# A change to a kernel

A Trainium2 kernel in raw Bass. Each change is traced through the code before it is run; then its result is given, and at the end why.

## The inputs

From the reference program:

~~~python
D_MODEL = 1024
BATCH = 1
SEQ = 256
DEPTH = 2
DEC_BATCH = 8
DEC_SEQ = 8
PAST_LEN = 2048
PAGE_SIZE = 128
D_MIX = 2 * D_MODEL
HG_WIDTH = D_MIX // 2
HG_KDIM = 128
HG_HEADS = HG_WIDTH // HG_KDIM
HG_VDIM = HG_WIDTH // HG_HEADS
HG_CHUNK = 32
LB_FLOOR = 1e-30
M_DINNER = D_MIX - HG_WIDTH
M_HEADDIM = 64
M_HEADS = M_DINNER // M_HEADDIM
M_DSTATE = 128
M_GROUPS = 2
CONV_W = 4
CONV_DIM = M_DINNER + 2 * M_GROUPS * M_DSTATE
M_CHUNK = 64
DT_MIN = 0.001
DT_MAX = 0.1
D_FF = 2816
EPS = 1e-6
PROJ_SIZES = (HG_HEADS * HG_KDIM, HG_HEADS * HG_KDIM, HG_HEADS * HG_VDIM, HG_HEADS * HG_VDIM, M_DINNER, CONV_DIM, M_HEADS)
D_PROJ = sum(PROJ_SIZES)
PROJ_SPLITS = tuple(int(s) for s in np.cumsum(PROJ_SIZES)[:-1])
kernel_name = "hymba_hgrn2_mamba2_macaron_step"
_drawn_inputs = setup_inputs
def setup_inputs(seed: int = 0) -> dict:
    key = jax.random.key(seed)
    ks = jax.random.split(key, 24)
    f32 = jnp.float32
    def nrm(k, shape, fan):
        return jax.random.normal(k, shape, f32) * (fan ** -0.5)
    def gauss(k, shape, s=1.0):
        return jax.random.normal(k, shape, f32) * s
    dt = jnp.exp(jax.random.uniform(ks[9], (DEPTH, M_HEADS), f32) * (math.log(DT_MAX) - math.log(DT_MIN)) + math.log(DT_MIN))
    return {
        "x_prompt": gauss(ks[0], (BATCH, SEQ, D_MODEL)),
        "x_sample": gauss(ks[1], (DEC_BATCH, DEC_SEQ, D_MODEL)),
        "state_hgrn": gauss(ks[2], (DEPTH, DEC_BATCH, HG_HEADS, HG_KDIM, HG_VDIM), 0.5),
        "state_ssm": gauss(ks[3], (DEPTH, DEC_BATCH, M_HEADS, M_HEADDIM, M_DSTATE), 0.5),
        "state_conv": gauss(ks[4], (DEPTH, DEC_BATCH, CONV_W - 1, CONV_DIM)),
        "w_in": nrm(ks[5], (DEPTH, D_MODEL, D_PROJ), D_MODEL),
        "hg_lb_logits": gauss(ks[6], (DEPTH, HG_HEADS * HG_KDIM)),
        "conv_w": nrm(ks[7], (DEPTH, CONV_W, CONV_DIM), CONV_W),
        "conv_b": gauss(ks[8], (DEPTH, CONV_DIM), 0.02),
        "dt_bias": dt + jnp.log(-jnp.expm1(-dt)),
        "a_log": jnp.log(jax.random.uniform(ks[10], (DEPTH, M_HEADS), f32, minval=1.0, maxval=16.0)),
        "d_skip": 1.0 + gauss(ks[11], (DEPTH, M_HEADS), 0.1),
        "hg_norm_w": 1.0 + gauss(ks[12], (DEPTH, HG_WIDTH), 0.05),
        "ssm_norm_w": 1.0 + gauss(ks[13], (DEPTH, M_DINNER), 0.05),
        "w_out": nrm(ks[14], (DEPTH, D_MIX, D_MODEL), D_MIX),
        "ffn1_w_gate": nrm(ks[15], (DEPTH, D_MODEL, D_FF), D_MODEL),
        "ffn1_w_up": nrm(ks[16], (DEPTH, D_MODEL, D_FF), D_MODEL),
        "ffn1_w_down": nrm(ks[17], (DEPTH, D_FF, D_MODEL), D_FF),
        "ffn2_w_gate": nrm(ks[18], (DEPTH, D_MODEL, D_FF), D_MODEL),
        "ffn2_w_up": nrm(ks[19], (DEPTH, D_MODEL, D_FF), D_MODEL),
        "ffn2_w_down": nrm(ks[20], (DEPTH, D_FF, D_MODEL), D_FF),
        "norm_gain": 1.0 + gauss(ks[21], (DEPTH, 6, D_MODEL), 0.05),
    }
def setup_inputs(seed=0):
    import zlib
    import numpy as np
    out = dict(_drawn_inputs(seed))
    spreads = {}
    factors = {}
    for name, (base, spread) in spreads.items():
        noise = np.random.default_rng([zlib.crc32(name.encode()), seed]).standard_normal(out[name].shape)
        drawn = base * np.exp(spread * noise) if base else spread * noise
        out[name] = __import__('jax').numpy.asarray(drawn.astype(out[name].dtype))
    for name, factor in factors.items():
        out[name] = (out[name] * factor).astype(out[name].dtype)
    return out
~~~

## The kernel

This version passes the check below. Parts that the changes do not touch are left out, as marked.

~~~python
from contextlib import ExitStack
import concourse.bass as bass
from concourse import mybir
F32 = mybir.dt.float32
F32R = mybir.dt.float32r
I32 = mybir.dt.int32
U8 = mybir.dt.uint8
ACT = mybir.ActivationFunctionType
ALU = mybir.AluOpType
ds = bass.ds
P = 128
LAYERS = 2
D = 1024
DT_ = D // P
SEQ = 256
NB, SL = 8, 8
NS = NB * SL
T = SEQ + NS
FF = 2816
FT = FF // P
KD = 128
HH_ = 8
HG = 4
MH, HD = 16, 64
PAIRS = MH // 2
CT = 12
# ... lines 27 to 29 left out
XBW = PADP + NB * PADS
# ... lines 31 to 34 left out
LB_FLOOR = 1e-30
QSCALE = KD ** -0.5
UNIT = 2048
# ... lines 38 to 43 left out
UNITS = U_DOWN2 + FT // 2
# ... lines 45 to 49 left out
C_GAIN, C_HGN, C_SSN, C_CB, C_CW, C_LBF, C_OML, C_DSK, C_DTB, C_A, C_END = (
    0, 48, 56, 64, 76, 124, 132, 140, 148, 164, 180)
NROW_A = 84
PROWC_AT = 128
# ... lines 54 to 57 left out
SPLIT_AT = (0, 8, 12)
# ... lines 59 to 61 left out
    def __init__(self, ctx, nc, name, per_layer, before=0):
        self.sem = ctx.enter_context(nc.semaphore(name))
        self.per_layer, self.before = per_layer, before
    def after(self, l, n):
        return l * self.per_layer + (n + self.before)
# ... lines 67 to 69 left out
def build(nc, a, o, ctx):
# ... lines 71 to 78 left out
        return nc.alloc_sbuf_tensor_at(name, shape, dtype, offset=at), (at + n + 31) // 32 * 32
# ... lines 80 to 82 left out
    XH, at = place("XH", [P, DT_, T], F32R, at)
    at_xl = at
    XL, at = place("XL", [P, DT_, T], F32R, at)
    at_hh = at
    HH, at = place("HH", [P, FT, T], F32R, at)
    at_hl = at
    HL, at = place("HL", [P, FT, T], F32R, at)
    RAW, at = place("RAW", [P, 2, UNIT], F32, at)
    WH, at = place("WH", [P, 2, UNIT], F32R, at)
    WL, at = place("WL", [P, 2, UNIT], F32R, at)
    IDENT, at = place("IDENT", [P, P], F32, at)
# ... lines 94 to 102 left out
    PALL, at = place("PALL", [P, LAYERS, C_END], F32, at)
    PAR, at = place("PAR", [P, C_END], F32, at)
# ... lines 105 to 109 left out
    DTR, _ = place("DTR", [P, T], F32, at_cumt)
    RINV, at = place("RINV", [P, T], F32, at)
    WDT, at = place("WDT", [P, DT_, 32], F32, at)
# ... lines 113 to 119 left out
    XROW, e = place("XROW", [P, 3, D], F32, arena)
# ... lines 121 to 123 left out
    LBW, ep = place("LBW", [P, 8, 8], F32, ep)
# ... lines 125 to 130 left out
    IBK, e = place("IBK", [NS, NB], I32, e)
    FB, e = place("FB", [NS, 2, NB], F32, e)
    MS, e = place("MS", [P, DT_, T], F32, arena)
    SQ, e = place("SQ", [P, DT_, T], F32, e)
# ... lines 135 to 139 left out
    YROW, _ = place("YROW", [P, 3, D], F32, at_sg)
# ... lines 141 to 144 left out
    PRE1, _ = place("PRE1", [P, HG, T], F32, at_hh + 8 * T * 4)
    KF1, _ = place("KF1", [P, HG, T], F32, at_hh + 12 * T * 4)
    QF1, _ = place("QF1", [P, HG, T], F32, at_hl + 8 * T * 4)
    VF1, _ = place("VF1", [P, HG, T], F32, at_hl + 12 * T * 4)
    GO1, _ = place("GO1", [P, HG, T], F32, at_hl + 4 * T * 4)
# ... lines 150 to 152 left out
    SQO, _ = place("SQO", [P, HG, T], F32, at_w)
    FS, _ = place("FS", [P, HG, T], F32, at_w)
    RTO, _ = place("RTO", [P, T], F32, at_w + HG * T * 4)
    QM, _ = place("QM", [P, 2, HG, P], F32, e)
    VF0, e = place("VF0", [P, HG, T], F32, e)
    PROJ = ((PRE0, KF0, QF0, VF0, GO0), (PRE1, KF1, QF1, VF1, GO1))
    at_apr = e
    APR, e = place("APR", [P, 2, HG, P], F32, e)
    ASM, e = place("ASM", [NS, HG, NS], F32, e)
# ... lines 162 to 164 left out
    VM, e = place("VM", [NS, NB // 2, KD], F32, e)
# ... lines 166 to 175 left out
    ACC0, _ = place("ACC0", [P, 4, XBW], F32, at_acc)
# ... lines 177 to 183 left out
    Z, _ = place("Z", [P, PAIRS, T], F32, at_hl + 8 * T * 4)
# ... lines 185 to 191 left out
    CS, _ = place("CS", [P, CT, 27], F32, at_ktok)
# ... lines 193 to 200 left out
    BMK, eco = place("BMK", [NS, NB // 2, P], F32, eco)
# ... lines 202 to 205 left out
    ST, _ = place("ST", [P, 2, 2, 2, P], F32, ebt)
    STS, e7 = place("STS", [NS, 2, 2, NS], F32, e6)
# ... lines 208 to 215 left out
    SQS, _ = place("SQS", [P, PAIRS, T], F32, at_xb)
    PS = ctx.enter_context(nc.psum_tensor("PS", [P, 8, 512], F32))
    def gain(l, i, k):
        return PALL[:, l, C_GAIN + 8 * i + k:C_GAIN + 8 * i + k + 1]
    def col(c):
        return PAR[:, c:c + 1]
    def sig(name, per_layer=0, before=0):
        return Signal(ctx, nc, name, per_layer, before)
    consts_done = sig("consts_done")
    iota_done = sig("iota_done")
# ... lines 226 to 232 stand in the diff
    const_step = sig("const_step")
    raw_landed = (sig("raw_landed0", 16 * UNITS // 2), sig("raw_landed1", 16 * UNITS // 2))
    hi_ready = sig("hi_ready", UNITS)
    lo_ready = sig("lo_ready", UNITS, 2)
    unit_done = sig("unit_done", UNITS, 2)
    par_ready = sig("par_ready", 1)
    presq_ready = sig("presq_ready", 24)
    bank_done = sig("bank_done", 3 * (DT_ - 1))
    postsq_ready = sig("postsq_ready", 3 * DT_)
    sqsum_ready = sig("sqsum_ready", 3 * (DT_ - 2))
    stat_ready = sig("stat_ready", 6)
# ... lines 244 to 247 left out
    xh_ready = sig("xh_ready", 20)
    xl_ready = sig("xl_ready", 20)
# ... lines 250 to 276 left out
    hs_in = tuple(sig(f"hs_in{s}", 2 * 16 * n) for s, n in enumerate(SLOT_HEADS))
    hs_stored = tuple(sig(f"hs_stored{s}", 2 * 16 * n, 16) for s, n in enumerate(SLOT_HEADS))
# ... lines 279 to 298 left out
    ah_ready = sig("ah_ready", 8)
    al_ready = sig("al_ready", 8)
# ... lines 301 to 335 left out
    ms_in = tuple(sig(f"ms_in{s}", 16 * n) for s, n in enumerate((3, 3, 2)))
    ms_stored = tuple(sig(f"ms_stored{s}", 16 * n, 16) for s, n in enumerate((3, 3, 2)))
# ... lines 338 to 362 left out
    y_stored = sig("y_stored")
    block = ctx.enter_context(nc.Block())
    def unit(u0, i=None, step=2):
        if i is None:
            return u0 % 2, u0, u0 // 2
# ... lines 368 to 375 stand in the diff
            src = w[ds(l, 1), :, ds(c0, 256)].rearrange("o (k p) c -> p (o k) c", p=P)
            sp.dma_start(RAW[:, slot, :].rearrange("p (k c) -> p k c", c=256), src).then_inc(raw_landed[slot].sem, 16)
        def fetch_rows(l, w, u, r0):
            slot, n, _ = u
            sp.wait_ge(lo_ready.sem, lo_ready.after(l, n) + (1 - 2))
            src = w[ds(l, 1), ds(r0, 256), :].rearrange("o (k p) c -> p (o k) c", p=P)
            sp.dma_start(RAW[:, slot, :].rearrange("p (k c) -> p k c", c=D), src).then_inc(raw_landed[slot].sem, 16)
# ... lines 383 to 390 left out
        def ssm_state_in(l, i):
            sp.wait_ge(ms_stored[i % 3].sem, ms_stored[i % 3].after(l, i // 3 * 16))
            sp.dma_start(SIN[i % 3][:],
                         a["state_ssm"][ds(l, 1), :, 2 * i:2 * i + 2].rearrange("o b h p n -> (h p) (o b) n")
                         ).then_inc(ms_in[i % 3].sem, 16)
        def ssm_states_out(l, i):
            sp.wait_ge(spn_ready.sem, spn_ready.after(l, i + 1))
            sp.dma_start(o["ssm_prompt"][ds(l, 1), 0, 2 * i:2 * i + 2].rearrange("o h p n -> (o h p) n"),
                         SP[:, i % 2, :]).then_inc(sp_stored[i % 2].sem, 16)
            sp.wait_ge(ssm_new.sem, ssm_new.after(l, i + 1))
            sp.dma_start(o["ssm_sample"][ds(l, 1), :, 2 * i:2 * i + 2].rearrange("o b h p n -> (h p) (o b) n"),
                         SIN[i % 3][:]).then_inc(ms_stored[i % 3].sem, 16)
        for l in range(LAYERS):
            ffn(l, U_UP1, U_DOWN1, "ffn1_w_gate", "ffn1_w_up", "ffn1_w_down")
            for g in range(2):
                for c, c0 in enumerate((COL_F, COL_Q, COL_V, COL_GO)):
# ... lines 407 to 412 left out
            for s in hs_stored:
                sp.wait_ge(s.sem, s.after(l, s.per_layer))
# ... lines 415 to 418 left out
            sp.wait_ge(xc_ready.sem, xc_ready.after(l, 2))
# ... lines 420 to 430 left out
        for c in range(4):
            d = slice(2 * P * c, 2 * P * c + 2 * P)
            sp.wait_ge(yout_ready.sem, 2 * c + 2)
            sp.dma_start(o["y_prompt"][0, :, d].rearrange("(n p) d -> p n d", p=P), YROW[:, 0:2, d]).then_inc(y_stored.sem, 16)
            sp.dma_start(o["y_sample"].rearrange("b t d -> (b t) d")[:, d], YROW[0:NS, 2, d]).then_inc(y_stored.sem, 16)
        sp.wait_ge(y_stored.sem, 128)
    @block.gpsimd
    def _(pool):
        nc.gpsimd.iota(IT[:], pattern=[[1, P]], base=0, channel_multiplier=0).then_inc(iota_done.sem, 1)
# ... lines 440 to 445 stand in the diff
            pool.wait_ge(dsel_ready.sem, j - 1)
            nc.gpsimd.tensor_tensor(DSEL[:], DSEL[:], IDENT[:, 32 * j:32 * j + MH], ALU.add).then_inc(dsel_ready.sem, 1)
        def blocked(src, n):
            return (src.rearrange("p (o v) -> p o v", o=1).broadcast_to([NS, NB // 2, n]),
                    BLK4[:].rearrange("p (b o) -> p b o", o=1).broadcast_to([NS, NB // 2, n]))
# ... lines 451 to 459 left out
        def hgrn(l, g):
            if g == 0:
                pool.wait_ge(unit_done.sem, unit_done.after(l, U_IN + 1))
# ... lines 463 to 469 left out
            for h in range(HG):
# ... lines 471 to 475 left out
                nc.gpsimd.tensor_tensor(VM[:], *blocked(VTOK[0:NS, 2, h * KD:(h + 1) * KD], KD),
# ... lines 477 to 487 left out
        def blocked_keys(g):
            nc.gpsimd.tensor_tensor(
                BMK[:], BTOK[0:NS, 2, g * P:(g + 1) * P].rearrange("p (o v) -> p o v", o=1).broadcast_to([NS, NB // 2, P]),
                BLK4[:].rearrange("p (b o) -> p b o", o=1).broadcast_to([NS, NB // 2, P]), ALU.mult).then_inc(bmk_ready.sem, 1)
        def mamba(l):
# ... lines 493 to 510 left out
            for j, n in enumerate(TURNS):
# ... lines 512 to 553 left out
    def _(act):
        def copy(out, in_, scale=1.0):
            return nc.scalar.activation(out, in_, ACT.Copy, scale=scale)
        def split_hi(l, u):
            slot, n, k = u
            act.wait_ge(raw_landed[slot].sem, raw_landed[slot].after(l, k * 16 + 16))
            act.wait_ge(unit_done.sem, unit_done.after(l, n) + (1 - 2))
            copy(WH[:, slot, :], RAW[:, slot, :]).then_inc(hi_ready.sem, 1)
        def ahead(u):
            return u[0], u[1] + 2, u[2] + 1
        with nc.allow_non_contiguous_dma("small parameter rows"):
            r = 0
            for name, n in (("norm_gain", 48), ("hg_norm_w", 8), ("ssm_norm_w", 8), ("conv_b", 12),
                            ("hg_lb_logits", 8)):
                src = a[name]
                if name == "norm_gain":
                    src = src.rearrange("l g d -> l (g d)")
                act.dma_start(PROWA[r:r + n, :, :], src.rearrange("l (r p) -> r l p", p=P)).then_inc(params_in.sem, 16)
                r += n
# ... lines 573 to 578 stand in the diff
            act.wait_ge(s.sem, 16)
        for n in (0, 2):
            t0, tn = TILES[n]
# ... lines 582 to 592 stand in the diff
            act.wait_ge(stat_ready.sem, stat_ready.after(l, n))
            nc.scalar.activation(to, ps, ACT.Ln, bias=EPST[:], scale=1.0 / D).then_inc(root_ready.sem, 1)
            act.wait_ge(root_ready.sem, root_ready.after(l, n))
            nc.scalar.activation(RINV[:], RINV[:], ACT.Exp, scale=-0.5).then_inc(rinv_ready.sem, 1)
        def pre_norm(l, i):
            to, ready = (HH, ah_ready) if i == 1 else (XH, xh_ready)
            for n, k in enumerate(ENTRY):
                x_of(l, i, n)
                copy(to[:, k], X[:, k], gain(l, 2 * i, k)).then_inc(ready.sem, 1)
# ... lines 602 to 607 stand in the diff
                    if c == 1:
                        split_hi(l, ahead(unit(U_IN)))
                    act.wait_ge(xn_ready.sem, xn_ready.after(l, 2 * c + 2))
                    copy(XH[:, 2 * c:2 * c + 2], XN[:, 2 * c:2 * c + 2]).then_inc(xh_ready.sem, 1)
        def post_norm(l, i, last_unit):
            nc.scalar.preload_act_table_set("natural_log_exp_and_others")
            for m in range(DT_):
                if m < DT_ - 1:
                    act.wait_ge(bank_done.sem, bank_done.after(l, 7 * i + m + 1))
                else:
                    act.wait_ge(unit_done.sem, unit_done.after(l, last_unit + 1))
                nc.scalar.activation(SQ[:, m], PS[:, m, 0:T], ACT.Square).then_inc(postsq_ready.sem, 1)
            inverse_root(l, 2 * i + 2, RINV[:].rearrange("p (b t) -> p b t", b=2), PS[:, 0:2, T:T + HALF_T])
        def ffn(l, f, up, down):
            def pair(j, par, gate, up_):
                act.wait_ge(unit_done.sem, unit_done.after(l, gate[1]) + 1)
                split_hi(l, ahead(gate))
                act.wait_ge(gr_ready.sem, gr_ready.after(l, j) + 1)
                nc.scalar.activation(SG[:, par], SG[:, par], ACT.Silu).then_inc(sg_ready.sem, 1)
                split_hi(l, ahead(up_))
                act.wait_ge(h_ready.sem, h_ready.after(l, j) + 1)
                copy(HH[:, ds(j * 2 - 22 * f, 2), :], HF[:, par]).then_inc(hh_ready.sem, 1)
# ... lines 630 to 632 left out
            act.wait_ge(unit_done.sem, unit_done.after(l, up + 20) + 1)
            split_hi(l, unit(up + 22))
            act.wait_ge(gr_ready.sem, gr_ready.after(l, 11 * f + 11))
            nc.scalar.activation(SG[:, 0], SG[:, 0], ACT.Silu).then_inc(sg_ready.sem, 1)
            split_hi(l, unit(up + 23))
            act.wait_ge(h_ready.sem, h_ready.after(l, 11 * f + 11))
            copy(HH[:, 20:22, :], HF[:, 0]).then_inc(hh_ready.sem, 1)
            with act.Fori(0, 4) as i:
                split_hi(l, unit(down + 2, i))
                split_hi(l, unit(down + 3, i))
            split_hi(l, unit(down + 10))
            if f == 0:
                split_hi(l, unit(down + 11))
            elif l + 1 < LAYERS:
                split_hi(l + 1, unit(0))
        def hgrn_state_in(l, g, h):
            s = h % 3
            act.wait_ge(hs_stored[s].sem, hs_stored[s].after(l, 16 * (g * SLOT_HEADS[s] + h // 3)))
            act.dma_start(HSIN[g][s][:],
                          a["state_hgrn"][ds(l, 1), :, ds(g * 4 + h, 1)].rearrange("o b h k v -> k (o b h) v")
                          ).then_inc(hs_in[s].sem, 16)
        def projected(l, g, c):
            u = unit(U_IN + 8 * g + c)
            act.wait_ge(unit_done.sem, unit_done.after(l, u[1]) + 1)
            if g == 0 and c:
                split_hi(l, ahead(u))
# ... lines 659 to 678 left out
            if g:
                split_hi(l, ahead(u))
        def conv_input(l, j):
            u = unit(U_IN + 16 + j)
            act.wait_ge(unit_done.sem, unit_done.after(l, u[1]) + 1)
# ... lines 684 to 688 left out
            split_hi(l, ahead(u))
        def values(l, g):
            for j, n in enumerate(TURNS):
# ... lines 692 to 709 left out
        def gate(l, j):
            u = unit(U_IN + 22 + j)
            act.wait_ge(unit_done.sem, unit_done.after(l, u[1]) + 1)
            b = 4 if j == 1 else 6
            nc.scalar.activation(Z[:, 2 * j:2 * j + 2, :], PS[:, b:b + 2, 0:T], ACT.Silu).then_inc(z_ready.sem, 1)
            split_hi(l, ahead(u))
        def hgrn(l, g):
# ... lines 717 to 760 left out
            nc.scalar.activation(RTO[:], RTO[:], ACT.Exp, scale=-0.5).then_inc(orinv_ready.sem, 1)
# ... lines 762 to 769 left out
            copy(HH[:, 4 * g:4 * g + 4, :], SQO[:]).then_inc(ohh_ready.sem, 1)
# ... lines 771 to 773 left out
        def softplus(l):
            nc.scalar.preload_act_table_set("natural_log_exp_and_others")
            for f in range(2):
                for r, n in ROWS:
                    if f == 0:
                        act.wait_ge(dt_step.sem, dt_step.after(l, 4))
                        nc.scalar.activation(DTW[r, 2, n], DTW[r, 1, n], ACT.Exp).then_inc(dt_exp.sem, 1)
# ... lines 781 to 783 left out
        def mamba(l):
# ... lines 785 to 788 left out
            for k, (r, n) in enumerate(ROWS):
                nc.scalar.activation(REM[r, n], PS[r, 1, 0:48].rearrange("p (n h) -> p n h", h=MH)[:, n], ACT.Exp).then_inc(rem_ready.sem, 1)
            nc.scalar.activation(REM[:, 3], PS[:, 1, 48:64], ACT.Exp).then_inc(rem_ready.sem, 1)
            nc.scalar.activation(ECX[:], PS[:, 1, 80:144].rearrange("p (n c) -> p n c", c=32)[:, :, 0:MH], ACT.Exp).then_inc(ecx_ready.sem, 1)
# ... lines 793 to 804 left out
            act.dma_start(o["conv_prompt"][ds(l, 1), 0].rearrange("o j c -> (o j) c"), CO[0:3, :]).then_inc(co_stored.sem, 16)
            act.dma_start(o["conv_sample"][ds(l, 1)].rearrange("o b j c -> (o b j) c"), CO[3:27, :]).then_inc(co_stored.sem, 16)
            def decays(i):
# ... lines 808 to 815 left out
                for h in range(2):
                    r = slice(HD * h, HD * h + HD)
                    nc.scalar.activation(DEC[r, i % 2], PS[r, 4 + h, SEQ + SL - 1:T:SL], ACT.Exp).then_inc(e_ready.sem, 1)
# ... lines 819 to 827 left out
            act.wait_ge(unit_done.sem, unit_done.after(l, last_gate[1]) + 1)
# ... lines 829 to 835 left out
            for i in range(PAIRS):
# ... lines 837 to 851 left out
                if i == 1:
                    split_hi(l, ahead(last_gate))
            nc.scalar.preload_act_table_set("natural_log_exp_and_others")
# ... lines 855 to 857 left out
            split_hi(l, unit(U_OUT + 2))
            split_hi(l, unit(U_OUT + 3))
            split_hi(l, unit(U_OUT + 4))
# ... lines 861 to 865 left out
            nc.scalar.activation(SQS[:, 0:2], SQS[:, 0:2], ACT.Exp, scale=-0.5).then_inc(srinv_ready.sem, 1)
            act.wait_ge(co_stored.sem, co_stored.after(l, 32))
            for c in range(4):
                act.wait_ge(ysn_ready.sem, ysn_ready.after(l, 2 * c + 2))
                copy(HH[:, 8 + 2 * c:10 + 2 * c, :], Z[:, 2 * c:2 * c + 2]).then_inc(yh_ready.sem, 1)
# ... lines 871 to 873 left out
            for i in range(5, 9):
                split_hi(l, unit(U_OUT + i))
        for l in range(LAYERS):
            act.dma_start(WDT[:, :, 0:MH], a["w_in"][ds(l, 1), :, COL_DT:COL_DT + MH].rearrange("o (k p) h -> p (o k) h", p=P)
# ... lines 878 to 881 left out
            act.dma_start(CROW[:], a["state_conv"][ds(l, 1)].rearrange("o b j (q c) -> (o b j q) c", q=4)).then_inc(crow_in.sem, 16)
# ... lines 883 to 894 left out
        for c in range(4):
# ... lines 896 to 898 left out
            copy(YROW[0:NS, 2, d], PS[0:NS, 2 * c + 1, 0:2 * P]).then_inc(yout_ready.sem, 1)
    @block.vector
    def _(dve):
        V = nc.vector
        def split_lo(l, u):
            slot, n, _ = u
            dve.wait_ge(hi_ready.sem, hi_ready.after(l, n) + 1)
            V.tensor_tensor(WL[:, slot, :], RAW[:, slot, :], WH[:, slot, :].bitcast(F32), ALU.subtract).then_inc(lo_ready.sem, 1)
# ... lines 907 to 915 left out
        V.memset(ONES[:], 1.0).then_inc(const_step.sem, 1)
        V.memset(EPST[:], EPS).then_inc(const_step.sem, 1)
        V.memset(TRI8P[:], 0.0).then_inc(tri8p_step.sem, 1)
        dve.wait_ge(iota_done.sem, 3)
        V.tensor_tensor(IX[:], IT[:], IS[:], ALU.bitwise_xor).then_inc(const_step.sem, 1)
        V.tensor_tensor(FIT[:], IT[:], IS[:], ALU.subtract).then_inc(const_step.sem, 1)
        dve.wait_ge(const_step.sem, 4)
        V.tensor_copy(FIX[:], IX[:]).then_inc(const_step.sem, 1)
        V.tensor_scalar(IDENT[:], FIT[:], 0.0, None, ALU.is_equal).then_inc(const_step.sem, 1)
        V.tensor_scalar(TRI[:], FIT[:], 0.0, None, ALU.is_ge).then_inc(const_step.sem, 1)
        V.tensor_scalar(USTR[:], FIT[:], 0.0, None, ALU.is_lt).then_inc(const_step.sem, 1)
        dve.wait_ge(const_step.sem, 8)
        V.scalar_tensor_tensor(TRI8[:], FIX[0:NS, 0:NS], 8.0, TRI[0:NS, 0:NS], ALU.is_lt, ALU.mult).then_inc(const_step.sem, 1)
        V.scalar_tensor_tensor(USTR8[:], FIX[0:NS, 0:NS], 8.0, USTR[0:NS, 0:NS], ALU.is_lt, ALU.mult).then_inc(const_step.sem, 1)
        V.tensor_tensor(FIT[:], FIX[:], TRI[:], ALU.mult).then_inc(const_step.sem, 1)
        dve.wait_ge(const_step.sem, 11)
# ... lines 932 to 934 left out
        for i in range(8):
            V.tensor_scalar(FGE[:, i], FIT[:], float(1 << i), None, ALU.is_ge).then_inc(const_step.sem, 1)
        dve.wait_ge(const_step.sem, 19)
        V.tensor_copy(MASK[:, 0], IDENT[:]).then_inc(const_step.sem, 1)
        V.tensor_tensor(MASK[:, 1:8], FGE[:, 0:7], FGE[:, 1:8], ALU.subtract).then_inc(const_step.sem, 1)
        V.tensor_scalar(FB[:, 0], IBK[:], 0.0, None, ALU.is_ge).then_inc(const_step.sem, 1)
        V.tensor_scalar(FB[:, 1], IBK[:], float(SL), None, ALU.is_ge).then_inc(const_step.sem, 1)
        for h in range(HG):
            V.tensor_scalar(SEL[:, h], IS[:], 32.0 * h, None, ALU.is_equal).then_inc(const_step.sem, 1)
        dve.wait_ge(const_step.sem, 23 + HG)
        for h in range(2):
            r, c = slice(32 * h, 32 * h + 32), slice(4 * h, 4 * h + 4)
            V.tensor_tensor(BLK4[r], FB[r, 0, c], FB[r, 1, c], ALU.subtract).then_inc((const_step, consts_done)[h].sem, 1)
# ... lines 948 to 950 left out
                      PS[:, 2:4, :].rearrange("p b (k t) -> p (b k) t", t=P)[:, :, 0:tn]).then_inc(x_ready.sem, 1)
        dve.wait_ge(params_turned.sem, 1)
        pa = PS[:, 6, 0:2 * NROW_A].rearrange("p (l c) -> p l c", l=2)
        V.tensor_copy(PALL[:, :, 0:C_CW], pa[:, :, 0:C_CW]).then_inc(params_done.sem, 1)
        V.tensor_copy(LBW[:, 0:2], pa[:, :, C_CW:NROW_A]).then_inc(params_done.sem, 1)
# ... lines 956 to 989 stand in the diff
                dve.wait_ge(xh_ready.sem, xh_ready.after(l, SPLIT_AT[1] + c + 1))
                V.tensor_tensor(XL[:, 2 * c:2 * c + 2], XN[:, 2 * c:2 * c + 2], XH[:, 2 * c:2 * c + 2].bitcast(F32),
                                ALU.subtract).then_inc(xl_ready.sem, 1)
            for k in range(DT_):
                V.scalar_tensor_tensor(XN[:, k], X[:, k], gain(l, 2, k), RINV[:], ALU.mult, ALU.mult).then_inc(xn_ready.sem, 1)
# ... lines 995 to 1000 left out
        def low_gained(l, i, n):
            k = ENTRY[n]
            if i == 1:
                dve.wait_ge(ah_ready.sem, ah_ready.after(l, n + 1))
            else:
                dve.wait_ge(xh_ready.sem, xh_ready.after(l, SPLIT_AT[i] + n + 1))
            hi, lo = (HH, HL) if i == 1 else (XH, XL)
            V.scalar_tensor_tensor(lo[:, k], X[:, k], gain(l, 2 * i, k), hi[:, k].bitcast(F32), ALU.mult, ALU.subtract
                                   ).then_inc((al_ready if i == 1 else xl_ready).sem, 1)
        def post_norm(l, i, last_unit):
            for m in range(1, DT_ - 1):
                dve.wait_ge(postsq_ready.sem, postsq_ready.after(l, 8 * i + m + 1))
                if m > 1:
                    dve.wait_ge(sqsum_ready.sem, sqsum_ready.after(l, 6 * i + m - 1))
                V.tensor_tensor(SQ[:, 0], SQ[:, 0], SQ[:, m], ALU.add).then_inc(sqsum_ready.sem, 1)
            dve.wait_ge(rinv_ready.sem, rinv_ready.after(l, 2 * i + 2))
            j = (1, 2, 0)[i]
            low = (lambda n: None) if i == 2 and l + 1 == LAYERS else (lambda n: low_gained(l + (i == 2), j, n))
# ... lines 1019 to 1024 stand in the diff
                dve.wait_ge(scaled_ready.sem, scaled_ready.after(l, 8 * i + n + 1))
                V.tensor_tensor(X[:, k], X[:, k], MS[:, k], ALU.add).then_inc(x_ready.sem, 1)
            scale(0)
            for n in range(DT_):
                if n + 1 < DT_:
                    scale(n + 1)
                add(n)
                if n:
                    low(n - 1)
            low(DT_ - 1)
# ... lines 1035 to 1038 left out
        def ffn(l, f, up, down):
            def pair(j, par, hl, gate, up_):
                dve.wait_ge(rinv_ready.sem, rinv_ready.after(l, 4 * f + 1))
                dve.wait_ge(unit_done.sem, unit_done.after(l, gate[1]) + 1)
# ... lines 1043 to 1047 left out
                dve.wait_ge(unit_done.sem, unit_done.after(l, up_[1]) + 1)
# ... lines 1049 to 1051 left out
                V.tensor_tensor(HL[:, hl, :], HF[:, par], HH[:, hl, :].bitcast(F32), ALU.subtract).then_inc(hl_ready.sem, 1)
            with dve.Fori(0, 5) as i:
                for s in range(2):
                    pair(i * 2 + (11 * f + s), s, ds(i * 4 + 2 * s, 2), unit(up + 2 * s, i, 4), unit(up + 2 * s + 1, i, 4))
# ... lines 1056 to 1072 left out
        def pick(l, g, i):
# ... lines 1074 to 1077 left out
            if i < 4:
                q = V.copy_predicated(ASM[:], MASK[0:NS, i:i + 1, 0:NS].broadcast_to([NS, HG, NS]),
                                      PS[0:NS, b + 2, 0:HG * NS].rearrange("p (h t) -> p h t", t=NS))
            q.then_inc(picked.sem, 1)
        def decays(l, g):
            pre, kf = PROJ[g][0:2]
            dve.wait_ge(fsig_ready.sem, fsig_ready.after(l, g * 4 + 2))
            for h in range(HG):
                w = [col(g * 4 + (b + h)) for b in (C_OML, C_LBF)]
                V.tensor_scalar(pre[:, h], pre[:, h], w[0], w[1], ALU.mult, ALU.add).then_inc(fk_ready.sem, 1)
                V.tensor_scalar(kf[:, h], kf[:, h], w[0], None, ALU.mult).then_inc(fk_ready.sem, 1)
        def older_tap(l, q, j):
            for c in range(4):
# ... lines 1091 to 1096 left out
                V.scalar_tensor_tensor(acc, XB[:, k, j:j + CVW], col(C_CW + CT * j + k), acc, ALU.mult, ALU.add).then_inc(tap_ready.sem, 1)
# ... lines 1098 to 1107 left out
        def hgrn(l, g):
            PRE, KF, QF, _, GO = PROJ[g]
# ... lines 1110 to 1115 left out
            for i, m in enumerate(LEVELS, 1):
                w1, w2 = halves(W[:, i % 2], m)
                k1, _ = halves(KF[:], m)
                _, q2 = halves(QF[:], m)
                s1, _ = halves(SUF[:], m)
# ... lines 1121 to 1146 left out
            for h in range(HG):
# ... lines 1148 to 1155 left out
                V.tensor_tensor(s, s, PS[:, 4:6, :], ALU.add).then_inc(snew_ready.sem, 1)
# ... lines 1157 to 1174 left out
            V.tensor_tensor(HL[:, c, :], SQO[:], HH[:, c, :].bitcast(F32), ALU.subtract).then_inc(ohl_ready.sem, 1)
# ... lines 1176 to 1182 left out
        def dt_first(l):
            dve.wait_ge(dturn_ready.sem, dturn_ready.after(l, 1))
            for r, n in ROWS:
                V.tensor_tensor(DTW[r, 0, n], PS[r, 0, T:T + 48].rearrange("p (n h) -> p n h", h=MH)[:, n],
                                PAR[r, C_DTB:C_DTB + MH].rearrange("p (o h) -> p o h", o=1).broadcast_to([r.stop, n.stop - n.start, MH]),
                                ALU.add).then_inc(dt_step.sem, 1)
# ... lines 1189 to 1191 left out
        def dt_rest(l):
# ... lines 1193 to 1197 left out
            step(2, lambda r, n: V.tensor_scalar(DTW[r, 1, n], DTW[r, 2, n], 1.0, -1.0, ALU.add, ALU.add))
            step(3, lambda r, n: V.tensor_scalar(DTW[r, 4, n], DTW[r, 1, n], 1e-30, None, ALU.max))
            step(4, lambda r, n: V.reciprocal(DTW[r, 4, n], DTW[r, 4, n]))
            step(5, lambda r, n: V.tensor_tensor(DTW[r, 3, n], DTW[r, 3, n], DTW[r, 4, n], ALU.mult))
            step(6, lambda r, n: V.scalar_tensor_tensor(DTW[r, 3, n], DTW[r, 1, n], 0.0, DTW[r, 3, n], ALU.is_equal, ALU.add))
            step(7, lambda r, n: V.tensor_tensor(DTW[r, 3, n], DTW[r, 3, n], DTW[r, 2, n], ALU.mult))
            step(8, lambda r, n: V.scalar_tensor_tensor(DTT[r, n], DTW[r, 0, n], 0.0, DTW[r, 3, n], ALU.max, ALU.add))
            step(9, lambda r, n: V.tensor_tensor(
                AT[r, n], DTT[r, n],
                PAR[r, C_A:C_A + MH].rearrange("p (o h) -> p o h", o=1).broadcast_to([r.stop, n.stop - n.start, MH]), ALU.mult))
        def spans(l, i):
# ... lines 1209 to 1213 left out
            for n, (t0, tn) in enumerate(TILES):
                for h in range(2):
                    q = V.tensor_scalar(ST[:, i % 2, n, h] if n < 2 else STS[:, i % 2, h], PS[0:tn, 4 + h, t0:t0 + tn],
                                        CUMS[0:tn, n, 2 * i + h:2 * i + h + 1], 0.0, ALU.subtract, ALU.min)
                if n:
                    q.then_inc(span_ready.sem, 1)
        def mamba(l):
# ... lines 1221 to 1225 left out
            for j, n in enumerate(TURNS):
# ... lines 1227 to 1233 left out
            for j, n in enumerate(TURNS):
# ... lines 1235 to 1241 left out
            def weigh(i):
# ... lines 1243 to 1248 left out
                V.tensor_tensor(s, s, GM[0:NS, 2, g:g + 1, 0:NS].broadcast_to([NS, 2, NS]), ALU.mult).then_inc(st_ready.sem, 1)
            weigh(0)
            for i in range(PAIRS):
# ... lines 1252 to 1256 left out
                V.tensor_tensor(s, s, PS[:, 2:4, :], ALU.add).then_inc(ssm_new.sem, 1)
# ... lines 1258 to 1262 left out
                V.scalar_tensor_tensor(XC[:, i], XC[:, i], col(C_DSK + i), PS[:, 0, 0:T], ALU.mult, ALU.add).then_inc(ydone.sem, 1)
# ... lines 1264 to 1267 left out
            for g in range(2):
                dve.wait_ge(sqs_ready.sem, sqs_ready.after(l, g + 1))
                s = SQS[:, 4 * g:4 * g + 2]
                V.tensor_tensor(s, s, SQS[:, 4 * g + 2:4 * g + 4], ALU.add).then_inc(sqssum_ready.sem, 1)
            for g in range(2):
                dve.wait_ge(sqssum_ready.sem, sqssum_ready.after(l, g + 1))
                V.tensor_tensor(SQS[:, 4 * g], SQS[:, 4 * g], SQS[:, 4 * g + 1], ALU.add).then_inc(sqssum_ready.sem, 1)
# ... lines 1275 to 1278 left out
            for k in range(PAIRS):
                V.scalar_tensor_tensor(Z[:, k], Z[:, k], col(C_SSN + k), SQS[:, k // 4], ALU.mult, ALU.mult).then_inc(ysn_ready.sem, 1)
            for c in range(4):
                dve.wait_ge(yh_ready.sem, yh_ready.after(l, c + 1))
                V.tensor_tensor(HL[:, 8 + 2 * c:10 + 2 * c, :], Z[:, 2 * c:2 * c + 2], HH[:, 8 + 2 * c:10 + 2 * c, :].bitcast(F32),
                                ALU.subtract).then_inc(yl_ready.sem, 1)
# ... lines 1285 to 1297 stand in the diff
            for c in range(8):
                if c == 1:
                    first_projected(l)
                if c == 2:
                    u = unit(U_IN + 2)
                    dve.wait_ge(unit_done.sem, unit_done.after(l, u[1]) + 1)
# ... lines 1304 to 1315 left out
                    first_weighted(l, 0)
            for g in range(2):
                hgrn(l, g)
            mamba(l)
            post_norm(l, 1, U_OUT + 7)
            ffn(l, 1, U_UP2, U_DOWN2)
# ... lines 1322 to 1330 stand in the diff
            q.then_inc(x_turned.sem, 1)
        pe.wait_ge(params_in.sem, 16 * 9)
        for l in range(LAYERS):
            pe.transpose(PS[:, 6, l * NROW_A:(l + 1) * NROW_A], PROWA[:, l, :], IDENT[0:NROW_A, 0:NROW_A])
            pe.transpose(PS[:, 7, l * 48:(l + 1) * 48], PROWB[:, l, :], IDENT[0:48, 0:48])
# ... lines 1336 to 1341 stand in the diff
            wh, wl = WH[:, slot, c:c + P], WL[:, slot, c:c + P]
            pe.matmul(out, wh, hi, start=first, stop=False)
            pe.matmul(out, wh, lo, start=False, stop=False)
            return pe.matmul(out, wl, hi, start=False, stop=last_)
        def by_columns(l, u, banks, hi=XH, lo=XL):
            slot, n, _ = u
            pe.wait_ge(lo_ready.sem, lo_ready.after(l, n) + 1)
            for s, b in enumerate(banks):
                for k in range(DT_):
                    q = dense(PS[:, b, 0:T], slot, k * 256 + s * P, hi[:, k], lo[:, k], k == 0, k == DT_ - 1)
            q.then_inc(unit_done.sem, 1)
# ... lines 1353 to 1368 stand in the diff
            for k in range(DT_):
                q = dense(PS[:, bank, 0:T], slot, k * 256 + s * P, XH[:, k], XL[:, k], k == 0, k == DT_ - 1)
            if s:
                q.then_inc(unit_done.sem, 1)
        def by_rows(l, u, k, first=False):
            slot, n, _ = u
            pe.wait_ge(lo_ready.sem, lo_ready.after(l, n) + 1)
            for kk in range(2):
                hi, lo = ((HH[:, k + kk, :], HL[:, k + kk, :]) if isinstance(k, int) else
                          (HH[:, ds(k + kk, 1), :].rearrange("p o t -> p (o t)"), HL[:, ds(k + kk, 1), :].rearrange("p o t -> p (o t)")))
                for m in range(DT_):
                    q = dense(PS[:, m, 0:T], slot, kk * D + m * P, hi, lo, first and kk == 0, False)
            q.then_inc(unit_done.sem, 1)
        def by_rows_last(l, u, k):
            slot, n, _ = u
            pe.wait_ge(lo_ready.sem, lo_ready.after(l, n) + 1)
            for m in range(DT_):
                for kk in range(2):
# ... lines 1387 to 1392 stand in the diff
                else:
                    pe.wait_ge(postsq_ready.sem, postsq_ready.after(l, 8 * i + 8))
# ... lines 1395 to 1400 stand in the diff
            with pe.Fori(0, 5) as i:
                pe.wait_ge(h_ready.sem, h_ready.after(l, i * 2 + (11 * f + 1)) + (1 - 2))
                by_columns(l, unit(up + 2, i, 4), (4, 5))
                pe.wait_ge(root_ready.sem, root_ready.after(l, 4 * f + 1))
                by_columns(l, unit(up + 3, i, 4), (6, 7))
# ... lines 1406 to 1410 left out
            slot, n, _ = unit(down)
            pe.wait_ge(lo_ready.sem, lo_ready.after(l, n) + 1)
            for m in (4, 5, 6, 7, 0, 1, 2, 3):
                if m == 0:
                    pe.wait_ge(h_ready.sem, h_ready.after(l, 11 * f + 11))
                for kk in range(2):
                    q = dense(PS[:, m, 0:T], slot, kk * D + m * P, HH[:, kk, :], HL[:, kk, :], kk == 0, False)
            q.then_inc(unit_done.sem, 1)
# ... lines 1419 to 1426 left out
        def scores(l, g, i):
            b = 3 * (i % 2)
            lhs, rhs = (PROJ[g][1][:], PROJ[g][2][:]) if i == 0 else (W[:, i % 2], W[:, i % 2])
            for n, (t0, tn) in enumerate(TILES if i < 4 else TILES[:2]):
# ... lines 1431 to 1434 left out
        def turn(src, n, bank, sem):
            t0, tn = TILES[n]
            for h in range(HG):
                q = pe.transpose(PS[0:tn, bank, h * KD:(h + 1) * KD], src[:, h, t0:t0 + tn], IDENT[:])
            q.then_inc(sem.sem, 1)
        def first_heads(l):
            for c in range(8):
                if c == 3:
                    pe.wait_ge(xl_ready.sem, xl_ready.after(l, SPLIT_AT[2]))
# ... lines 1444 to 1446 left out
                    for n, (t0, tn) in enumerate(TILES):
# ... lines 1448 to 1458 left out
                elif c < 3:
                    by_columns(l, unit(U_IN + c), (2 * c, 2 * c + 1), HH, HL)
                else:
                    by_columns(l, unit(U_IN + c), (2 * (c % 4), 2 * (c % 4) + 1))
                if c == 1:
# ... lines 1464 to 1467 left out
                    for k in range(DT_):
# ... lines 1469 to 1474 left out
        def hgrn(l, g):
# ... lines 1476 to 1488 left out
            for j, n in enumerate(TURNS[:2]):
# ... lines 1490 to 1510 left out
            if g == 1:
                for c in range(3):
                    q = pe.transpose(PS[:, 5, c * 96:(c + 1) * 96], CROW[:, c * P:(c + 1) * P], IDENT[0:96, 0:96])
# ... lines 1514 to 1744 left out
    return tuple(r.results[0][name] for name, _ in _OUTS)
~~~

## The check

Each version is built for the chip and then run in the instruction-level simulator with its race detector on. The run must end, and the outputs must be finite and agree with the reference within bounds. A version can fail by a data race, a semaphore race, a deadlock, NaN or inf, wrong values, a read of memory that it has not written, or a refusal by the build. The simulator fills memory that was never written with NaN and refuses most reads of bytes that still belong to an earlier tile.

## Change 1, to the kernel above

~~~diff
--- before.py
+++ after.py
@@ -226,7 +226,9 @@
     params_in = sig("params_in")
     params_turned = sig("params_turned")
     params_done = sig("params_done")
-    x_rows_in = sig("x_rows_in")
+    x_rows_in = tuple(sig(f"x_rows_in{n}") for n in range(3))
+    fill_ready = sig("fill_ready")
+    bank_free = sig("bank_free", 6)
     x_turned = sig("x_turned")
     lb_step = sig("lb_step")
     lb_exp = sig("lb_exp")
@@ -368,8 +370,9 @@
         return u0 % 2, i * step + u0, i * (step // 2) + u0 // 2
     @block.sync
     def _(sp):
-        sp.dma_start(XROW[:, 0:2, :], a["x_prompt"][0].rearrange("(n p) d -> p n d", p=P)).then_inc(x_rows_in.sem, 16)
-        sp.dma_start(XROW[0:NS, 2, :], a["x_sample"].rearrange("b t d -> (b t) d")).then_inc(x_rows_in.sem, 16)
+        for n in range(2):
+            sp.dma_start(XROW[:, n, :], a["x_prompt"][0, n * P:(n + 1) * P, :]).then_inc(x_rows_in[n].sem, 16)
+        sp.dma_start(XROW[0:NS, 2, :], a["x_sample"].rearrange("b t d -> (b t) d")).then_inc(x_rows_in[2].sem, 16)
         def fetch_columns(l, w, u, c0):
             slot, n, _ = u
             sp.wait_ge(lo_ready.sem, lo_ready.after(l, n) + (1 - 2))
@@ -440,6 +443,7 @@
         nc.gpsimd.iota(IS[:], pattern=[[0, P]], base=0, channel_multiplier=1).then_inc(iota_done.sem, 1)
         nc.gpsimd.iota(IBK[:], pattern=[[-SL, NB]], base=0, channel_multiplier=1).then_inc(iota_done.sem, 1)
         nc.gpsimd.memset(WDT[:, :, MH:32], 0.0).then_inc(wdt_zero.sem, 1)
+        nc.gpsimd.memset(HH[:, 0:2, :], 0.0).then_inc(fill_ready.sem, 1)
         pool.wait_ge(const_step.sem, 8)
         nc.gpsimd.tensor_tensor(DSEL[:], IDENT[:, 0:MH], IDENT[:, 32:32 + MH], ALU.add).then_inc(dsel_ready.sem, 1)
         for j in (2, 3):
@@ -573,6 +577,7 @@
             act.dma_start(PROWB[:, :, :], a["conv_w"].rearrange("l j (c p) -> (j c) l p", p=P)).then_inc(params_in.sem, 16)
             for n, name in enumerate(("dt_bias", "a_log", "d_skip")):
                 act.dma_start(PROWC[:, n, :, :], a[name].rearrange("(o l) h -> o l h", o=1)).then_inc(params_in.sem, 16)
+        nc.scalar.preload_act_table_set("natural_log_exp_and_others")
         act.wait_ge(const_step.sem, 2)
         for s in (s2_stored, *hs_stored, *ms_stored, *sp_stored):
             copy(FREE[:], EPST[:]).then_inc(s.sem, 16)
@@ -582,11 +587,8 @@
             act.wait_ge(x_turned.sem, n + 1)
             copy(X[:, :, t0:t0 + tn],
                  PS[:, 2 * n:2 * n + 2, :].rearrange("p b (k t) -> p (b k) t", t=P)[:, :, 0:tn]).then_inc(x_ready.sem, 1)
+        split_hi(0, unit(0))
         act.wait_ge(lb_step.sem, 3)
-        nc.scalar.activation(LBW[:, 3:5], LBW[:, 3:5], ACT.Exp).then_inc(lb_exp.sem, 1)
-        nc.scalar.activation(PALL[:, :, C_A:C_A + MH], PS[:, 7, PROWC_AT + 2 * MH:PROWC_AT + 4 * MH].rearrange("p (l h) -> p l h", h=MH),
-                             ACT.Exp).then_inc(lb_exp.sem, 1)
-        split_hi(0, unit(0))
         def x_of(l, i, n):
             act.wait_ge(x_ready.sem, x_ready.after(l, 8 * i + n - 7) if i or l else x_ready.before)
         def inverse_root(l, n, to, ps):
@@ -602,6 +604,9 @@
                 nc.scalar.activation(SQ[:, k], X[:, k], ACT.Square).then_inc(presq_ready.sem, 1)
                 if n == 3:
                     split_hi(l, unit((U_UP1, U_IN, U_UP2)[i] + 1))
+            if l == 0 and i == 0:
+                nc.scalar.activation(LBW[:, 3:5], LBW[:, 3:5], ACT.Exp).then_inc(lb_exp.sem, 1)
+                nc.scalar.activation(PALL[:, :, C_A:C_A + MH], PALL[:, :, C_A:C_A + MH], ACT.Exp).then_inc(lb_exp.sem, 1)
             inverse_root(l, 2 * i + 1, RINV[:], PS[:, 7, 0:T])
             if i == 1:
                 for c in range(4):
@@ -956,34 +961,36 @@
         V.tensor_copy(PALL[:, :, C_CW:C_LBF], PS[:, 7, 0:96].rearrange("p (l c) -> p l c", l=2)).then_inc(params_done.sem, 1)
         pc = PS[:, 7, PROWC_AT:PROWC_AT + 6 * MH].rearrange("p (n l h) -> p n l h", n=3, l=LAYERS)
         V.tensor_copy(PALL[:, :, C_DTB:C_DTB + MH], pc[:, 0]).then_inc(params_done.sem, 1)
+        V.tensor_copy(PALL[:, :, C_A:C_A + MH], pc[:, 1]).then_inc(params_done.sem, 1)
         for h in range(2):
             r = slice(HD * h, HD * h + HD)
             V.tensor_copy(PALL[r, :, C_DSK:C_DSK + PAIRS], pc[r, 2, :, h::2]).then_inc(params_done.sem, 1)
-        dve.wait_ge(params_done.sem, 6)
+        dve.wait_ge(params_done.sem, 7)
         V.tensor_scalar(PALL[:, :, C_GAIN + 8:C_GAIN + 16], PALL[:, :, C_GAIN + 8:C_GAIN + 16], 0.5, None, ALU.mult).then_inc(params_done.sem, 1)
         V.tensor_scalar(PALL[:, :, C_GAIN + 40:C_GAIN + 48], PALL[:, :, C_GAIN + 40:C_GAIN + 48], 0.5, None, ALU.mult).then_inc(params_done.sem, 1)
         V.tensor_tensor(LBW[:, 2], LBW[:, 0], LBW[:, 1], ALU.max).then_inc(lb_step.sem, 1)
         dve.wait_ge(lb_step.sem, 1)
         V.tensor_tensor(LBW[:, 3], LBW[:, 0], LBW[:, 2], ALU.subtract).then_inc(lb_step.sem, 1)
         V.tensor_tensor(LBW[:, 4], LBW[:, 1], LBW[:, 2], ALU.subtract).then_inc(lb_step.sem, 1)
-        dve.wait_ge(lb_exp.sem, 2)
-        V.tensor_tensor(LBW[:, 5], LBW[:, 3], LBW[:, 4], ALU.add).then_inc(lb_step.sem, 1)
-        dve.wait_ge(lb_step.sem, 4)
-        V.reciprocal(LBW[:, 6], LBW[:, 5]).then_inc(lb_step.sem, 1)
-        dve.wait_ge(lb_step.sem, 5)
-        V.tensor_tensor(LBW[:, 3], LBW[:, 3], LBW[:, 6], ALU.mult).then_inc(lb_step.sem, 1)
-        V.tensor_tensor(LBW[:, 4], LBW[:, 4], LBW[:, 6], ALU.mult).then_inc(lb_step.sem, 1)
-        dve.wait_ge(lb_step.sem, 7)
-        V.tensor_tensor(LBW[:, 5], LBW[:, 3], LBW[:, 4], ALU.add).then_inc(lb_step.sem, 1)
-        V.tensor_tensor(LBW[:, 0], LBW[:, 3], LBW[:, 3], ALU.subtract).then_inc(lb_step.sem, 1)
-        dve.wait_ge(lb_step.sem, 9)
-        V.tensor_tensor(LBW[:, 1], LBW[:, 5], LBW[:, 3], ALU.subtract).then_inc(lb_step.sem, 1)
-        dve.wait_ge(lb_step.sem, 10)
-        V.tensor_scalar(PALL[:, :, C_LBF:C_LBF + 8], LBW[:, 0:2], LB_FLOOR, None, ALU.max).then_inc(lb_step.sem, 1)
-        V.tensor_scalar(PALL[:, :, C_OML:C_OML + 8], LBW[:, 0:2], -1.0, 1.0, ALU.mult, ALU.add).then_inc(lb_step.sem, 1)
-        V.tensor_scalar(PALL[:, :, C_A:C_A + MH], PALL[:, :, C_A:C_A + MH], -1.0, None, ALU.mult).then_inc(lb_step.sem, 1)
-        dve.wait_ge(lb_step.sem, 13)
-        dve.wait_ge(params_done.sem, 8)
+        dve.wait_ge(params_done.sem, 9)
+        def lower_bounds():
+            dve.wait_ge(lb_exp.sem, 2)
+            V.tensor_tensor(LBW[:, 5], LBW[:, 3], LBW[:, 4], ALU.add).then_inc(lb_step.sem, 1)
+            dve.wait_ge(lb_step.sem, 4)
+            V.reciprocal(LBW[:, 6], LBW[:, 5]).then_inc(lb_step.sem, 1)
+            dve.wait_ge(lb_step.sem, 5)
+            V.tensor_tensor(LBW[:, 3], LBW[:, 3], LBW[:, 6], ALU.mult).then_inc(lb_step.sem, 1)
+            V.tensor_tensor(LBW[:, 4], LBW[:, 4], LBW[:, 6], ALU.mult).then_inc(lb_step.sem, 1)
+            dve.wait_ge(lb_step.sem, 7)
+            V.tensor_tensor(LBW[:, 5], LBW[:, 3], LBW[:, 4], ALU.add).then_inc(lb_step.sem, 1)
+            V.tensor_tensor(LBW[:, 0], LBW[:, 3], LBW[:, 3], ALU.subtract).then_inc(lb_step.sem, 1)
+            dve.wait_ge(lb_step.sem, 9)
+            V.tensor_tensor(LBW[:, 1], LBW[:, 5], LBW[:, 3], ALU.subtract).then_inc(lb_step.sem, 1)
+            dve.wait_ge(lb_step.sem, 10)
+            V.tensor_scalar(PALL[:, :, C_LBF:C_LBF + 8], LBW[:, 0:2], LB_FLOOR, None, ALU.max).then_inc(lb_step.sem, 1)
+            V.tensor_scalar(PALL[:, :, C_OML:C_OML + 8], LBW[:, 0:2], -1.0, 1.0, ALU.mult, ALU.add).then_inc(lb_step.sem, 1)
+            V.tensor_scalar(PALL[:, :, C_A:C_A + MH], PALL[:, :, C_A:C_A + MH], -1.0, None, ALU.mult).then_inc(lb_step.sem, 1)
+            dve.wait_ge(lb_step.sem, 13)
         def pre_norm(l):
             dve.wait_ge(rinv_ready.sem, rinv_ready.after(l, 3))
             def low(c):
@@ -1019,6 +1026,8 @@
             order = ENTRY if l + 1 < LAYERS or i < 2 else END
             def scale(n):
                 k = order[n]
+                if k == 6:
+                    dve.wait_ge(bank_free.sem, bank_free.after(l, 2 * i + 2))
                 V.scalar_tensor_tensor(MS[:, k], PS[:, k, 0:T], gain(l, 2 * i + 1, k), RINV[:], ALU.mult, ALU.mult).then_inc(scaled_ready.sem, 1)
             def add(n):
                 k = order[n]
@@ -1285,13 +1294,14 @@
             for i in range(5, 9):
                 split_lo(l, unit(U_OUT + i))
         for l in range(LAYERS):
-            V.tensor_copy(PAR[:].rearrange("p (o c) -> p o c", o=1), PALL[:, ds(l, 1), :]).then_inc(par_ready.sem, 1)
-            dve.wait_ge(par_ready.sem, par_ready.after(l, 1))
             if l == 0:
                 split_lo(l, unit(0))
                 for n in range(DT_):
                     low_gained(l, 0, n)
                 split_lo(l, unit(1))
+                lower_bounds()
+            V.tensor_copy(PAR[:].rearrange("p (o c) -> p o c", o=1), PALL[:, ds(l, 1), :]).then_inc(par_ready.sem, 1)
+            dve.wait_ge(par_ready.sem, par_ready.after(l, 1))
             ffn(l, 0, U_UP1, U_DOWN1)
             post_norm(l, 0, U_DOWN1 + 10)
             pre_norm(l)
@@ -1322,9 +1332,15 @@
             post_norm(l, 2, U_DOWN2 + 10)
     @block.tensor
     def _(pe):
+        def hold_clock(bank, count):
+            for _ in range(count):
+                q = pe.matmul(PS[:, bank, T:T + P], IDENT[:], IDENT[:], start=True, stop=True)
+            return q
+        pe.wait_ge(const_step.sem, 6)
+        hold_clock(7, 5)
         pe.wait_ge(consts_done.sem, 1)
-        pe.wait_ge(x_rows_in.sem, 32)
         for n, (t0, tn) in enumerate(TILES):
+            pe.wait_ge(x_rows_in[n].sem, 16)
             for k in range(DT_):
                 c = (k % 4) * P
                 q = pe.transpose(PS[:, 2 * n + k // 4, c:c + tn], XROW[0:tn, n, k * P:(k + 1) * P], IDENT[0:tn, 0:tn])
@@ -1336,6 +1352,11 @@
         pe.matmul(PS[:, 7, PROWC_AT:PROWC_AT + 6 * MH], ONES[0:1, :], PROWC[:].rearrange("p n l h -> p (n l h)"), start=True, stop=True
                   ).then_inc(params_turned.sem, 1)
         pe.wait_ge(x_ready.sem, x_ready.before)
+        pe.wait_ge(fill_ready.sem, 1)
+        hold_clock(4, 8)
+        for w in (512, 320, 256, 128):
+            for _ in range(4):
+                pe.matmul(PS[:, 4, 0:w], HH[:, 0, 0:P], HH[:, 0:2, :].rearrange("p k t -> p (k t)")[:, 0:w], start=True, stop=True)
         for _ in range(2):
             pe.matmul(PS[:, 5, 0:8], ONES[:], ONES[:, 0:8], start=True, stop=True).then_inc(unit_done.sem, 1)
         def dense(out, slot, c, hi, lo, first, last_):
@@ -1353,16 +1374,24 @@
         def by_arrival(l, u, banks, i):
             slot, n, _ = u
             pe.wait_ge(lo_ready.sem, lo_ready.after(l, n) + 1)
-            hi, lo, ready, before = (HH, HL, al_ready, 0) if i == 1 else (XH, XL, xl_ready, SPLIT_AT[i])
+            hi, lo, rounded, ready, before = (HH, HL, ah_ready, al_ready, 0) if i == 1 else (XH, XL, xh_ready, xl_ready, SPLIT_AT[i])
             for n, k in enumerate(ENTRY):
+                if n == 0:
+                    pe.wait_ge(rounded.sem, rounded.after(l, before + 1))
+                    pe.matmul(PS[:, banks[0], 0:T], WH[:, slot, k * 256:k * 256 + P], hi[:, k], start=True, stop=False)
+                    pe.matmul(PS[:, banks[0], 0:T], WL[:, slot, k * 256:k * 256 + P], hi[:, k], start=False, stop=False)
+                    pe.wait_ge(ready.sem, ready.after(l, before + 1))
+                    pe.matmul(PS[:, banks[0], 0:T], WH[:, slot, k * 256:k * 256 + P], lo[:, k], start=False, stop=False)
+                    q = dense(PS[:, banks[1], 0:T], slot, k * 256 + P, hi[:, k], lo[:, k], True, False)
+                else:
+                    pe.wait_ge(ready.sem, ready.after(l, before + n + 1))
+                    for s, b in enumerate(banks):
+                        q = dense(PS[:, b, 0:T], slot, k * 256 + s * P, hi[:, k], lo[:, k], False, n == DT_ - 1)
+                if n == DT_ - 1:
+                    q.then_inc(unit_done.sem, 1)
                 pe.wait_ge(presq_ready.sem, presq_ready.after(l, 8 * i + n + 1))
                 q = pe.matmul(PS[:, 7, 0:T], ONES[:], SQ[:, k], start=(n == 0), stop=(n == DT_ - 1))
-                if n == DT_ - 1:
-                    q.then_inc(stat_ready.sem, 1)
-                pe.wait_ge(ready.sem, ready.after(l, before + n + 1))
-                for s, b in enumerate(banks):
-                    q = dense(PS[:, b, 0:T], slot, k * 256 + s * P, hi[:, k], lo[:, k], n == 0, n == DT_ - 1)
-            q.then_inc(unit_done.sem, 1)
+            q.then_inc(stat_ready.sem, 1)
         def half_unit(l, u, bank, s):
             slot, n, _ = u
             pe.wait_ge(lo_ready.sem, lo_ready.after(l, n) + 1)
@@ -1387,6 +1416,8 @@
                     q = dense(PS[:, m, 0:T], slot, kk * D + m * P, HH[:, k + kk, :], HL[:, k + kk, :], False, kk == 1)
                 q.then_inc((bank_done if m < DT_ - 1 else unit_done).sem, 1)
         def post_stat(l, i):
+            pe.wait_ge(postsq_ready.sem, postsq_ready.after(l, 8 * i + 5))
+            hold_clock(4, 3).then_inc(bank_free.sem, 1)
             for m in (0, DT_ - 1):
                 if m == 0:
                     pe.wait_ge(sqsum_ready.sem, sqsum_ready.after(l, 6 * i + 6))
@@ -1395,6 +1426,7 @@
                 for b in range(2):
                     q = pe.matmul(PS[:, b, T:T + HALF_T], ONES[:], SQ[:, m, b * HALF_T:(b + 1) * HALF_T], start=(m == 0), stop=(m > 0))
             q.then_inc(stat_ready.sem, 1)
+            hold_clock(6, 12).then_inc(bank_free.sem, 1)
         def ffn(l, f, up, down):
             by_arrival(l, unit(up), (0, 1), 2 * f)
             by_columns(l, unit(up + 1), (2, 3))
~~~

### Trace

1. Hunks in diff order.
- Signals: `x_rows_in` becomes three; `fill_ready` and `bank_free` (per layer 6, before 0) are new.
- Sync: three loads of `XROW`, one signal each.
- Pool: `memset(HH[:, 0:2, :], 0.0)` increments `fill_ready`.
- Scalar: an earlier table preload; `split_hi(0, unit(0))` moves before the `lb_step` wait; the two Exps move into the first `pre_norm`, and a_log is now read from `PALL`.
- Vector: a `C_A` copy from bank 7; `params_done` waits 7 and 9; the bounds chain becomes `lower_bounds()`, called after `split_lo(l, unit(1))`; the `PAR` copy follows it; `scale` waits on `bank_free` at k == 6.
- Tensor: `hold_clock` writes columns 320:448 of banks 7, 4 and 6; fill matmuls write bank 4; `by_arrival` is reordered; `post_stat` gains two bursts.

2. Row loads. Tile 0 reads `XROW[:, 0]` after `x_rows_in[0]` reaches 16, and tile 2 reads `XROW[0:64, 2]` after `x_rows_in[2]` does. Each signal has one DMA, so 16 means that load has landed in full.

3. First burst. Is `IDENT` written at `const_step` 6? The printed Vector increments are ONES 1, EPST 2, IX 3, FIT 4, FIX 5, IDENT 6. Vector is a strict FIFO and 4 is awaited before FIX, so 6 means IDENT. Bank 7 has no reader yet; the later parameter matmuls into it come from the same Tensor queue.

4. Fill matmuls. Bank 4 last held tile 2 of x (banks 4 and 5), copied out by Scalar. `pe.wait_ge(x_ready.sem, x_ready.before)` precedes the burst. The read `HH[:, 0:2, :]` flattens to 640 elements, and the widest use is 512, one full bank. All 640 are zeroed by Pool and guarded by `fill_ready`. Both operands are F32R; a zero memset from Pool into SBUF is ordinary work for that engine. The first later HH write is Scalar's `copy(HH[...], HF...)` in ffn, which sits behind `unit_done` increments issued after these matmuls. Whether any parameter row buffer lies in the first 2560 bytes of HH is in left-out lines.

5. `params_done`. Copies: PALL 1, LBW 2, conv weights 3, dt_bias 4, a_log 5, two d_skip halves 7. Two gain scalings reach 9. Both new constants agree. `pc[:, 1]` is a_log, the second of the three names, the same 32 columns that the old Exp read.

6. Moved Exps. Scalar still executes `act.wait_ge(lb_step.sem, 3)` before `pre_norm`. Increment 3 comes after Vector's wait for `params_done` 7, so LBW and `C_A` in PALL are ready. Could the SQ writes now hit LBW before Exp reads it? SQ is at arena+10240, and LBW's address is left out. In the passing code Scalar also wrote SQ while Vector's bounds chain was still unordered with it, so an overlap there would already have raced. XL and WL are new earlier Vector writers ahead of the chain; no printed line puts LBW under them.

7. Cycle check at the start. Scalar: `split_hi(0, unit 0)` needs `unit_done` 1, from the Tensor pair of bank-5 matmuls, which needs `x_ready`, `fill_ready` and parameters. Scalar has issued its two x copies before this. Vector: `split_lo(0)`, eight `low_gained`, `split_lo(1)`, then `lb_exp` 2. Scalar issues `split_hi` of unit 1 at n = 3, needing `unit_done` 2, then the Exps, then waits for `stat_ready`. Tensor's statistic needs all eight `xl_ready`, which Vector gave before its `lb_exp` wait. No cycle forms.

8. Parameter bank 7 against the statistic. Tensor writes bank 7 after `lo_ready` of unit 0; Vector issued that `split_lo` after waiting `params_done` 9. Scalar no longer reads bank 7 for a_log, so nothing collides. `PAR` is copied after `lower_bounds` has waited `lb_step` 13, and before ffn.

9. `by_arrival`, n = 0. Bank 0 gets WH·hi start=True, WL·hi, then WH·lo: the same three products. Bank 1 uses `dense(..., True, False)`. For n = 1..7 first is False, and n = 7 has stop. `rounded` counts: i = 0 waits 1, i = 2 waits 13 of `xh_ready`, i = 1 waits 1 of `ah_ready`; these match the Scalar copies and `low_gained`. WL is covered by `lo_ready`.

10. Is bank 0 free at that earlier point? After a post_norm, `xh_ready` for n = 0 follows add(0), which follows scale(0) and scale(1) on Vector. The old code wrote bank 7 at presq n = 0 and banks 0 and 1 at `xl_ready` n = 0, after scale(2). For that to be clean, the first three entries of `ENTRY` are 7, 0 and 1, with 7 in the first two. The new write is clean if 0 is also in the first two, as in (7, 0, 1) or (0, 7, 1); a start of (7, 1, 0) would collide. `ENTRY` is left out, so this stays a residual risk. Scalar's own read of the bank 0 statistic precedes its copy.

11. `unit_done` now fires before the last statistic matmul. It still marks the last dense product. SQ is rewritten only after `inverse_root`, which waits `stat_ready`, now on the last statistic matmul.

12. `post_stat`. Burst on bank 4 waits postsq 8i+5, meaning squares m = 0..4 are out of bank 4. Vector's scale of bank 4 needs `rinv_ready`, hence `stat_ready`, issued later. Burst on bank 6 follows the postsq 8i+8 wait, so Scalar has left bank 6. Vector's k == 6 waits 6l+2i+2: first 2, middle (l = 0, i = 2) 6, last (l = 1, i = 2) 12. Tensor gives two per call, 12 in all. start=True clears bits in the bank but not data; columns 0:320 are finished sums, so their values stay. What Tensor's bursts need from Vector, the `sqsum_ready` sums, Vector gives before its `bank_free` wait, so no cycle.

13. Weighing. Counts, products and guards agree on the printed lines. The riskiest new access is bank 0 written on `rounded`, closed by `x_ready` of add(0) after scale(1) if `ENTRY` puts 0 in its first two; next is the placement of LBW and the parameter rows. A pass is the forecast; a data race would be the likeliest failure.

Verdict before the run: it passes the check (chance of passing: 80 in 100).

### Result

The version was refused by the build.

~~~text
AssertionError: memset: ap has dtype dt.float32r, which MEMSET cannot write (the compiler back end fails NEFF generation with NCC_IXCG864, an ISA check); memset a float32 bitcast of the access pattern instead, ap.bitcast(dt.float32), which fills it with the constant's float32 bits (a float32r matmul truncates the low 12 mantissa bits of whatever the tile holds)
  line 1775, in kernel: trunk(nc, a, o)
  line 69, in trunk: build(nc, a, o, ctx)
  line 440, in build: @block.gpsimd
  line 446, in _: nc.gpsimd.memset(HH[:, 0:2, :], 0.0).then_inc(fill_ready.sem, 1)
~~~

## Trying a fix

The message says that a memset cannot write an access pattern of dtype float32r. `HH` is placed as F32R, and the added Pool line `nc.gpsimd.memset(HH[:, 0:2, :], 0.0)` passes that view unchanged, so the build stops at line 446 in the gpsimd block, before anything is simulated. Step 4 of the trace took this memset for ordinary work. The repair has to write the same bytes through a float32 view, which leaves the later F32R reads by the fill matmuls as they are: zero has the same bits in both dtypes. Changing the view at the memset is enough; redeclaring `HH` would alter every dense product. The other printed memsets write `ONES`, `EPST`, `WDT` and `TRI8P`; `WDT` is F32, and the rest stand in the passing kernel.

~~~diff
--- before.py
+++ after.py
@@ -444,5 +444,5 @@
         nc.gpsimd.iota(IBK[:], pattern=[[-SL, NB]], base=0, channel_multiplier=1).then_inc(iota_done.sem, 1)
         nc.gpsimd.memset(WDT[:, :, MH:32], 0.0).then_inc(wdt_zero.sem, 1)
-        nc.gpsimd.memset(HH[:, 0:2, :], 0.0).then_inc(fill_ready.sem, 1)
+        nc.gpsimd.memset(HH[:, 0:2, :].bitcast(F32), 0.0).then_inc(fill_ready.sem, 1)
         pool.wait_ge(const_step.sem, 8)
         nc.gpsimd.tensor_tensor(DSEL[:], IDENT[:, 0:MH], IDENT[:, 32:32 + MH], ALU.add).then_inc(dsel_ready.sem, 1)
~~~

The bitcast is the form that the kernel already uses on `HH` as a Vector input, and the memset then names a dtype that it can write. The zeros and the `fill_ready` count stay the same. The build stopped before simulation, so a second fault may be hidden: the early write of bank 0 against Vector's scale, which rests on the left-out `ENTRY`, or a parameter buffer that shares bytes with `HH`. These likely hold, so a pass is expected. Chance of passing: 80 in 100.

The patched version passed the check.

The patched version passed, which confirms the cause; it was not run on a chip. The patch cures the fault: MEMSET now has an output dtype that it can write, the fill keeps its bytes and its `fill_ready` increment, and no wait is added. It gives up no part of the change. The forecast's "These likely hold" rested on left-out lines. The run showed no fault from them, but it tested all the hunks together and proves none alone. The try's remark that redeclaring `HH` "would alter every dense product" is too wide: dense products that take `XH` and `XL`, such as those of `half_unit`, do not read `HH`.

## Why change 1 failed

The rule that decides the case is the build's own: MEMSET's output must have a dtype that it can write, whatever the value of the fill. It stands for the back end's ISA check, so the view has to change even though the bytes do not. No printed line before the change fills `HH` with a memset. The printed lines that write it as F32R are Scalar copies, and the memset of `WDT` has an F32 output.

On a chip. The build refuses this version, so no program exists and nothing reaches a chip.

The trace in hindsight. Step 4 went wrong. It noted "Both operands are F32R" and at once called "a zero memset from Pool into SBUF" ordinary work for that engine. It tested engine and memory but assumed that the dtype was legal for MEMSET. The printed code held a clue: the placement line gives `HH` F32R, while `WDT[:, :, MH:32]`, the memset just above, writes an `F32` buffer. The Vector lines that read a rounded half use `.bitcast(F32)`, though their outputs in `WL`, `HL` and `XL` stay F32R, so the idiom hints at the issue without proving it.

Step 10's risk about `ENTRY` and step 6's about `LBW` are not borne out: the patched version keeps those lines and passed.

To carry over. When a change adds a memset, look up the dtype with which the tile was placed: a float32r tile needs a view of a dtype that MEMSET can write, such as `.bitcast(F32)`, as the MEMSET output, even for a fill of zero.
